# A change to a kernel

A Trainium2 kernel in Tile. Each change is traced through the code before it is run; then its result is given, and at the end why.

## The inputs

From the reference program:

~~~python
D_MODEL = 1024
BATCH = 1
SEQ = 1024
DEPTH = 2
GRID_W = 64
Q_BLOCK = 128
EPS = 1e-6
MIN_FORGET = 1e-20
A_HEADS = 6
A_KV_HEADS = 2
A_GROUP = A_HEADS // A_KV_HEADS
A_HEAD_DIM = 64
A_AXIS_DIM = A_HEAD_DIM // 2
ROPE_THETA = 10000.0
A_WIDTH = A_HEADS * A_HEAD_DIM
A_KV_WIDTH = A_KV_HEADS * A_HEAD_DIM
B_HEADS = 4
B_HEAD_DIM = 48
B_V_DIM = 2 * B_HEAD_DIM
B_QK_WIDTH = B_HEADS * 2 * B_HEAD_DIM
B_WIDTH = B_HEADS * B_V_DIM
C_HEADS = 4
C_KEY_DIM = 64
C_VAL_DIM = 64
C_KEY_WIDTH = C_HEADS * C_KEY_DIM
C_VAL_WIDTH = C_HEADS * C_VAL_DIM
C_CHUNK = 16
D_MIX = A_WIDTH + B_WIDTH + C_VAL_WIDTH
IN_SPLITS = (A_WIDTH, A_KV_WIDTH, A_KV_WIDTH,
             B_QK_WIDTH, B_QK_WIDTH, B_WIDTH,
             C_KEY_WIDTH, C_KEY_WIDTH, C_KEY_WIDTH, C_VAL_WIDTH, C_VAL_WIDTH)
IN_COLS = A_WIDTH + 2 * A_KV_WIDTH + 2 * B_QK_WIDTH + B_WIDTH + 3 * C_KEY_WIDTH + 2 * C_VAL_WIDTH
D_FF = 2816
CONV_W = 3
kernel_name = 'hymba_style_bidir_hybrid_trunk'
def setup_inputs(seed: int = 0) -> dict:
    key = jax.random.key(seed)
    ks = jax.random.split(key, 17)
    f32 = jnp.float32
    def nrm(k, shape, scale):
        return jax.random.normal(k, shape, f32) * scale
    def gain(k, shape):
        return 1.0 + 0.02 * jax.random.normal(k, shape, f32)
    return {
        'x': nrm(ks[0], (BATCH, SEQ, D_MODEL), 1.0),
        'attn_norm': gain(ks[1], (DEPTH, D_MODEL)),
        'w_in': nrm(ks[2], (DEPTH, D_MODEL, IN_COLS), D_MODEL ** -0.5),
        'a_q_norm': gain(ks[3], (DEPTH, A_HEAD_DIM)),
        'a_k_norm': gain(ks[4], (DEPTH, A_HEAD_DIM)),
        'b_q_norm': gain(ks[5], (DEPTH, B_HEAD_DIM)),
        'b_k_norm': gain(ks[6], (DEPTH, B_HEAD_DIM)),
        'b_lambda': nrm(ks[7], (DEPTH, 4, B_HEAD_DIM), 0.1),
        'b_sub_norm': gain(ks[8], (DEPTH, B_WIDTH)),
        'c_lb_logits': nrm(ks[9], (DEPTH, C_KEY_WIDTH), 0.5),
        'c_out_norm': gain(ks[10], (DEPTH, C_VAL_WIDTH)),
        'w_out': nrm(ks[11], (DEPTH, D_MIX, D_MODEL), D_MIX ** -0.5),
        'ffn_norm': gain(ks[12], (DEPTH, D_MODEL)),
        'w_up': nrm(ks[13], (DEPTH, D_MODEL, 2 * D_FF), D_MODEL ** -0.5),
        'conv_w': nrm(ks[14], (DEPTH, CONV_W, D_FF), CONV_W ** -0.5),
        'conv_b': nrm(ks[15], (DEPTH, D_FF), 0.02),
        'w_down': nrm(ks[16], (DEPTH, D_FF, D_MODEL), D_FF ** -0.5),
    }
def setup_inputs(seed=0):
    import zlib
    import numpy as np
    out = dict(_drawn_inputs(seed))
    spreads = {}
    factors = {'a_q_norm': 8.0,
     'a_k_norm': 8.0,
     'b_q_norm': 4.756,
     'b_k_norm': 4.95,
     'b_lambda': 2.768,
     'b_sub_norm': 4.349,
     'c_lb_logits': 3.367,
     'c_out_norm': 6.844,
     'ffn_norm': 2.848,
     'conv_b': 3.957}
    for name, (base, spread) in spreads.items():
        noise = np.random.default_rng([zlib.crc32(name.encode()), seed]).standard_normal(out[name].shape)
        drawn = base * np.exp(spread * noise) if base else spread * noise
        out[name] = __import__('jax').numpy.asarray(drawn.astype(out[name].dtype))
    for name, factor in factors.items():
        out[name] = (out[name] * factor).astype(out[name].dtype)
    return out
~~~

## The kernel

This version passes the check below. Parts that the changes do not touch are left out, as marked.

~~~python
import math
from contextlib import ExitStack
import concourse.bass as bass
import concourse.tile as tile
from concourse import mybir
from concourse._compat import with_exitstack
F32 = mybir.dt.float32
F32R = mybir.dt.float32r
F16 = mybir.dt.float16
U8 = mybir.dt.uint8
AF = mybir.ActivationFunctionType
ALU = mybir.AluOpType
AX = mybir.AxisListType.X
P = 128
D = 1024
T = 1024
KC = D // P
NT = T // P
DEPTH = 2
EPS = 1e-6
MIN_FORGET = 1e-20
D_FF = 2816
NFF = D_FF // P
NGRP = NFF // 2
LEVELS = (1, 2, 4, 8, 16, 32, 64)
A_H, A_KV, A_D = 6, 2, 64
B_H, B_D, B_V = 4, 48, 96
CIN = 256
PP_GA, PP_GF, PP_LB, PP_SUB = 0, 16, 32, 36
PP_CW, PP_CB, PP_N = 44, 44 + 2 * NFF * 3, 44 + 2 * NFF * 4
BR_GQ, BR_GK, BR_BQ, BR_BK, BR_CG, BR_LAM, BR_N = 0, 64, 128, 176, 224, 480, 672
OUT_ORDER = (0, 4, 1, 5, 2, 6, 3, 7)
NSLOT = 13
NR = 8
NX = 16
NWEIGHT = 10
NHALF = 2
ORDER = "b00 b01 b10 b11 b20 b21 b30 b31 a00 a01 a10 a11 a20 a21 a30 a31 a40 a41 a50 a51"
AHEAD = 4
RATIO = (3, 2)
def run_beside(main, beside, last):
    for _ in main:
        for b in list(beside):
            b[2] += b[1]
            while b[2] >= 1.0:
                b[2] -= 1.0
                if next(b[0], False) is False:
                    beside.remove(b)
                    break
    for g, _, _ in beside:
        if g is not last:
            for _ in g:
                pass
class Trunk:
    def __init__(self, ctx, tc, ins, out):
        self.tc, self.nc, self.i, self.out = tc, tc.nc, ins, out
        nc = tc.nc
        self.cp = ctx.enter_context(tc.tile_pool(name="const", bufs=1))
        self.u = ctx.enter_context(tc.tile_pool(name="u", bufs=NSLOT))
        self.x = ctx.enter_context(tc.tile_pool(name="x", bufs=NX))
        self.r8 = ctx.enter_context(tc.tile_pool(name="r8", bufs=NR))
        self.h = ctx.enter_context(tc.tile_pool(name="h", bufs=NHALF))
        self.w = ctx.enter_context(tc.tile_pool(name="w", bufs=NWEIGHT))
        self.sm = ctx.enter_context(tc.tile_pool(name="sm", bufs=4))
        self.lp = ctx.enter_context(tc.tile_pool(name="lp", bufs=1))
        self.dr = ctx.enter_context(tc.tile_pool(name="dr", bufs=1, space=bass.MemoryType.DRAM))
        self.ps2 = ctx.enter_context(tc.tile_pool(name="ps2", bufs=2, space=bass.MemoryType.PSUM))
        self.ps1 = ctx.enter_context(tc.tile_pool(name="ps1", bufs=2, space=bass.MemoryType.PSUM))
        self.n = 0
        def const(name, shape, dt=F32):
            t = self.cp.tile(shape, dt, name=name, tag=name)
            return t
# ... lines 73 to 87 left out
        self.mask = const("mask", [P, 2, len(LEVELS), 64], U8)
        self.late_consts = False
        self.lbp = const("lbp", [P, DEPTH, 4])
        self.rope = const("rope", [P, 2, NT, 32])
        self.fa = const("fa", [P, 2, 4])
        nc.vector.memset(self.fa, A_D**-0.5)
        nc.vector.memset(self.fa[:, 1, 2:4], 1.0)
        self.fb = const("fb", [P, 2, 8])
        nc.vector.memset(self.fb, 1.0)
        for h in range(B_H):
            slope = 2.0 ** (-8.0 * (h + 1) / B_H)
            nc.vector.memset(self.fb[:, h // 2, 4 * (h % 2) : 4 * (h % 2) + 2], B_D**-0.5 / slope)
    def slot(self, shape, dt=F32, name="u"):
        self.n += 1
        return self.u.tile(shape, dt, name=f"{name}_{self.n}", tag="u")
    def half(self, shape, name):
        self.n += 1
        return self.h.tile(shape, F32, name=f"{name}_{self.n}", tag="h")
    def xslot(self, shape, dt=F32, name="x"):
        self.n += 1
        return self.x.tile(shape, dt, name=f"{name}_{self.n}", tag="x")
    def rslot(self, shape, dt=F32, name="r"):
        self.n += 1
        return self.r8.tile(shape, dt, name=f"{name}_{self.n}", tag="r")
    def wslot(self, shape, dt=F32, name="w"):
        self.n += 1
        return self.w.tile(shape, dt, name=f"{name}_{self.n}", tag="w")
    def small(self, shape, dt=F32, name="s", bufs=None):
        self.n += 1
        return self.sm.tile(shape, dt, name=f"{name}_{self.n}", tag=name, bufs=bufs)
    def bank2(self, shape, dt=F32):
        self.n += 1
        return self.ps2.tile(shape, dt, name=f"pa_{self.n}", tag="pa")
    def bank1(self, shape, dt=F32, tag="pb"):
        self.n += 1
        return self.ps1.tile(shape, dt, name=f"{tag}_{self.n}", tag=tag)
    def load_late_consts(self):
        nc = self.nc
        m = self.slot([P, 896], name="mtmp")
        nc.sync.dma_start(m, self.i["c_mask"])
        nc.gpsimd.tensor_copy(self.mask.rearrange("p d l t -> p (d l t)"), m)
        for j in range(2):
            w = self.slot([P, 960], name="ttmp")
            nc.sync.dma_start(w, self.i["c_toep"][j])
            nc.gpsimd.tensor_copy(self.toep[:, 960 * j : 960 * j + 960], w)
        nc.sync.dma_start(self.rope, self.i["c_rope"])
    def rsqrt(self, out, ss, n, shape):
        nc = self.nc
        nc.vector.tensor_scalar(out, ss, 1.0 / n, EPS, op0=ALU.mult, op1=ALU.add)
        w = 1
        for s in shape:
            w *= s
        e = self.mhalf[:, :w]
        nc.gpsimd.tensor_tensor(out, out, e, op=ALU.pow)
# ... lines 142 to 181 left out
        ps = self.bank1([P, NT])
# ... lines 183 to 195 left out
    def mm_feature_major(self, ps, wh, wl, xh, xl, ks):
        nc = self.nc
        n = len(ks)
        for j, k in enumerate(ks):
            for w, x, first, last in ((wh(k), xh[k], j == 0, False), (wh(k), xl[k], False, False), (wl(k), xh[k], False, j == n - 1)):
                for hf in range(2):
                    nc.tensor.matmul(ps[:, hf * 512 : hf * 512 + 512], w, x[:, hf * 512 : hf * 512 + 512], start=first, stop=last)
    def mm_token_major(self, ps, t, W, xh, xl, cols):
        nc = self.nc
        ts = slice(t * P, (t + 1) * P)
        kp = KC // len(W)
        for k in range(KC):
            wh, wl = W[k // kp]
            for x, w, first, last in ((xh[k], wh, k == 0, False), (xh[k], wl, False, False), (xl[k], wh, False, k == KC - 1)):
                nc.tensor.matmul(ps, x[:, ts], w[:, k % kp, :cols], start=first, stop=last)
# ... lines 211 to 214 left out
            def group(name, j, cols):
                kp = 4 if cols == 256 else 2
                for m in range(KC // kp):
                    plan.append((i[name][l, j, m], [P, kp, cols]))
            def blocks(name, js):
                for j in js:
                    plan.append((i[name][l, j], [P, KC, P]))
# ... lines 222 to 241 left out
    def down_order(hf):
        return range(NGRP) if hf == 0 else range(NGRP - 1, -1, -1)
    def prefetch(self, n, raw=1):
        nc = self.nc
        stop = len(self.plan) if self.stop is None else self.stop
        want = min(stop, self.given + n + raw)
        while len(self.raws) < want:
            src, shape = self.plan[len(self.raws)]
            w = self.wslot(shape, name="wraw")
            nc.sync.dma_start(w, src)
            self.raws.append(w)
            split = min(stop, self.given + n)
            while len(self.ready) < min(split, len(self.raws)):
                self.split_next()
        while len(self.ready) < min(stop, self.given + n):
            self.split_next()
    def split_next(self):
        nc = self.nc
        j = len(self.ready)
        w, shape = self.raws[j], self.plan[j][1]
        h = self.wslot(shape, F32R, name="wh")
        lo = self.wslot(shape, F32R, name="wl")
        nc.scalar.activation(h, w, AF.Copy)
        nc.vector.tensor_tensor(lo, w, h, op=ALU.subtract)
        self.ready.append((h, lo))
    def take(self, n=1):
        self.prefetch(n, 0)
        got = self.ready[self.given : self.given + n]
        self.given += n
        return got
    def layer_params(self, l):
        nc = self.nc
        br = self.lp.tile([P, BR_N], F32, name=f"br{l}", tag="br")
        nc.sync.dma_start(br, self.i["p_br"][l])
        self.br = br
        self.gb = self.lp.tile([P, B_D], F32, name=f"gb{l}", tag="gb")
        nc.gpsimd.tensor_tensor(self.gb, br[:, BR_BQ : BR_BQ + B_D], br[:, BR_BK : BR_BK + B_D], op=ALU.mult)
    def lam(self, l):
        nc = self.nc
        init = 0.8 - 0.6 * math.exp(-0.3 * l)
        lp = self.br[:, BR_LAM : BR_LAM + 192].rearrange("p (a b d) -> p a b d", a=2, b=2)
        pr = self.small([P, 2, 48], name="lam_p", bufs=1)
        e = self.small([P, 2], name="lam_e", bufs=1)
        nl = self.small([P, 1], name="nlam", bufs=2)
        nc.vector.tensor_tensor(pr, lp[:, :, 0, :], lp[:, :, 1, :], op=ALU.mult)
        nc.vector.tensor_reduce(e, pr, axis=AX, op=ALU.add)
        nc.scalar.activation(e, e, AF.Exp)
        nc.vector.tensor_tensor(nl, e[:, 1:2], e[:, 0:1], op=ALU.subtract)
        nc.vector.tensor_scalar(nl, nl, -init, None, op0=ALU.add)
        sub = self.small([P, B_H], name="gsub", bufs=2)
        nc.vector.tensor_scalar(sub, self.pp[:, PP_SUB + l * B_H : PP_SUB + (l + 1) * B_H], 1.0 - init, None, op0=ALU.mult)
        return nl, sub
    def proj_cvg(self, p, xh, xl, r):
        nc = self.nc
        W = self.take(2)
# ... lines 297 to 315 left out
    def proj_cz(self, l, p, xh, xl, rbc):
        nc = self.nc
        res = []
        for j in range(3):
# ... lines 320 to 325 left out
            if j == 0:
                s = self.slot([P, T], name="csg")
                nc.scalar.activation(s, z, AF.Sigmoid)
                nc.gpsimd.tensor_tensor(z, z, s, op=ALU.mult)
            else:
                nc.scalar.activation(z, z, AF.Sigmoid)
# ... lines 332 to 336 left out
    def proj_a(self, xh, xl, r):
        nc = self.nc
        gq, gk = (self.br[:, o : o + A_D].unsqueeze(1) for o in (BR_GQ, BR_GK))
        for grp in range(2):
            outs = [(self.aq[4 * grp :],)] * (4, 2)[grp] + [(self.akd[k, 0], self.akd[k, 1]) for k in range(2 * grp)]
            W = self.take(2)
            for t4 in range(NT // 4):
                ps = self.bank2([P, 4, 4, A_D])
                sq = self.slot([P, 4, 4, A_D], name="asq")
                q = self.slot([P, 4, 4, A_D], name="aqr")
                for b in range(4):
                    self.mm_token_major(ps[:, b], 4 * t4 + b, W, xh, xl, 256)
                    if b < 3:
                        yield
                rt = [r[:, t : t + 1] for t in range(4 * t4, 4 * t4 + 4)]
                for b in range(4):
                    nc.scalar.activation(sq[:, b], ps[:, b], AF.Square, scale=rt[b])
                for b in range(4):
                    for hs, g in ((slice(0, 4), gq),) if grp == 0 else ((slice(0, 2), gq), (slice(2, 4), gk)):
                        g = g.broadcast_to([P, hs.stop - hs.start, A_D])
                        nc.vector.scalar_tensor_tensor(q[:, b, hs], ps[:, b, hs], rt[b], g, op0=ALU.mult, op1=ALU.mult)
                yield
                ss = self.small([P, 4, 4], name="ass")
                sf = ss.rearrange("p b h -> p (b h)")
                nc.vector.tensor_reduce(ss, sq, axis=AX, op=ALU.add)
                self.rsqrt(sf, sf, A_D, [16])
                nc.vector.tensor_tensor(ss, ss, self.fa[:, grp].unsqueeze(1).broadcast_to([P, 4, 4]), op=ALU.mult)
                nc.vector.tensor_tensor(q, q, ss.unsqueeze(3).broadcast_to([P, 4, 4, A_D]), op=ALU.mult)
                c, s = (self.rope[:, j, 4 * t4 : 4 * t4 + 4].unsqueeze(2).broadcast_to([P, 4, 8, 32]) for j in range(2))
                qv, sv = (x.rearrange("p b h (y d) -> p b (h y) d", y=2) for x in (q, sq))
                nc.gpsimd.tensor_tensor(sv, qv, s, op=ALU.mult)
                nc.vector.tensor_tensor(qv, qv, c, op=ALU.mult)
                nc.vector.tensor_tensor(q[:, :, :, 0:32], q[:, :, :, 0:32], sq[:, :, :, 32:64], op=ALU.subtract)
                nc.vector.tensor_tensor(q[:, :, :, 32:64], q[:, :, :, 32:64], sq[:, :, :, 0:32], op=ALU.add)
                yield from self.turn([(q[:, 2 * j : 2 * j + 2], A_D, outs, 4 * t4 + 2 * j) for j in range(2)])
                self.prefetch(2, 1)
    def proj_b(self, pr, xh, xl, r):
        nc = self.nc
        W = self.take(4)
        for t2 in range(NT // 2):
            ps = self.bank2([P, 2, 512])
            v = ps[:, :, :384].rearrange("p b (s d) -> p b s d", d=B_D)
            sq = self.slot([P, 2, 8, B_D], name="bsq")
            q = self.slot([P, 2, 8, B_D], name="bqk")
            for b in range(2):
                self.mm_token_major(ps[:, b, :384], 2 * t2 + b, W, xh, xl, 384)
                for e in range(2) if b else ():
                    rt = r[:, 2 * t2 + e : 2 * t2 + e + 1]
                    nc.scalar.activation(sq[:, e], v[:, e], AF.Square, scale=rt)
                    nc.scalar.activation(q[:, e], v[:, e], AF.Copy, scale=rt)
                yield
            ss = self.small([P, 2, 8], name="bss")
            nc.vector.tensor_reduce(ss, sq, axis=AX, op=ALU.add)
            self.rsqrt(ss.rearrange("p b h -> p (b h)"), ss.rearrange("p b h -> p (b h)"), B_D, [16])
            nc.vector.tensor_tensor(ss, ss, self.fb[:, pr].unsqueeze(1).broadcast_to([P, 2, 8]), op=ALU.mult)
            nc.vector.tensor_tensor(q, q, ss.unsqueeze(3).broadcast_to([P, 2, 8, B_D]), op=ALU.mult)
            qv = q.rearrange("p b (j s i) d -> p (b j) s i d", j=2, s=2)[:, :, 0]
            g = self.gb.unsqueeze(1).unsqueeze(1).broadcast_to([P, 4, 2, B_D])
            nc.gpsimd.tensor_tensor(qv, qv, g, op=ALU.mult)
            later = []
            for j in range(2):
                h = 2 * pr + j
                outs = [(self.bq[2 * h :],)] * 2 + [(self.bk[h, k, 0], self.bk[h, k, 1]) for k in range(2)]
                later.append((q[:, :, 4 * j : 4 * j + 4], B_D, outs, 2 * t2))
            yield from self.turn(later)
            self.prefetch(t2 + 1, 1)
    def proj_v(self, xh, xl, r):
        nc = self.nc
        self.v = []
        for grp in range(2):
            W = self.take(2)
            vs = [self.rslot([P, 2, 512], F32R, name="v") for _ in range(NT // 2)]
            self.v.append([vs[t // 2][:, t % 2] for t in range(NT)])
            for t4 in range(NT // 4):
                ps = self.bank2([P, 4, 256])
                for b in range(4):
                    self.mm_token_major(ps[:, b], 4 * t4 + b, W, xh, xl, 256)
                    if b < 3:
                        yield
                ev = [(ps[:, b], r[:, 4 * t4 + b : 4 * t4 + b + 1], self.v[grp][4 * t4 + b]) for b in range(4)]
                for src, rt, v in ev:
                    nc.scalar.activation(v[:, 0:256], src, AF.Copy, scale=rt)
                for src, rt, v in ev:
                    nc.vector.scalar_tensor_tensor(v[:, 256:320], src[:, 192:256], rt, v[:, 192:256], op0=ALU.mult, op1=ALU.subtract)
                    nc.vector.scalar_tensor_tensor(v[:, 320:512], src[:, 0:192], rt, v[:, 0:192], op0=ALU.mult, op1=ALU.subtract)
                yield
                if grp == 0:
                    self.prefetch(2, 0)
    def recurrence(self, p, V, G, q, ff, fb):
        nc = self.nc
        F = (ff, fb)
        KX, QP, TT = [], [], []
# ... lines 429 to 432 left out
        ks = self.slot([P, T], name="ksum")
        nc.gpsimd.tensor_tensor(ks, KX[0], KX[1], op=ALU.add)
        QB = []
        for d in range(2):
# ... lines 437 to 441 left out
            for hd in range(2):
                nc.gpsimd.memset(x[64 - hd * 64 : 128 - hd * 64, :, hd, :], 0.0)
            QB.append(x)
            yield
        nc.vector.tensor_tensor(ks, ks, q, op=ALU.mult)
        ps = self.bank1([P, NT, 2])
        for c in range(NT):
            nc.tensor.matmul(ps[:, c, :], ks[:, c * P : (c + 1) * P], self.hsel, start=True, stop=True)
        dv = self.small([P, NT, 2], name="cdv", bufs=2)
        nc.vector.tensor_copy(dv, ps)
        A = []
        for hd in range(2):
            a = self.rslot([P, NT, P], name="ca")
            nc.gpsimd.tensor_tensor(
                a, self.ident.unsqueeze(1).broadcast_to([P, NT, P]), dv[:, :, hd : hd + 1].broadcast_to([P, NT, P]), op=ALU.mult
            )
            A.append(a.rearrange("p c t -> p (c t)"))
            yield
        cur = [F[0], F[1]]
        off = 0
        for li, h in enumerate(LEVELS):
            nb = 64 // h
            nn = T // (2 * h)
            for d in range(2):
                side = 1 - d
                qv = QP[d].rearrange("p (n w h) -> p n w h", w=2, h=h)
                for hf in range(2):
                    x = QB[d][:, hf]
                    for hd in range(2):
                        rows = slice(hd * 64, hd * 64 + 64)
                        nc.scalar.activation(x[rows, hd, :], qv[rows, hf * nn // 2 : (hf + 1) * nn // 2, side, :], AF.Copy)
                    ps = self.bank1([P, 4, 2, nb, h], tag=("pt", "pb")[d])
# ... lines 474 to 491 left out
        KT = []
# ... lines 493 to 502 left out
        SB = []
        for d in range(2):
            S = self.half([P, NT, 64], "cs")
# ... lines 506 to 509 left out
            for c in order:
                for hd in range(2):
                    rows = slice(hd * 64, hd * 64 + 64)
                    nc.tensor.matmul(ps[rows, c, :], KT[d][:, c, rows], V[:, c, rows], start=True, stop=True)
            for j, c in enumerate(order):
                to = c + 1 if d == 0 else c - 1
                if j == 0:
# ... lines 517 to 520 left out
            for hd in range(2):
                rows = slice(hd * 64, hd * 64 + 64)
                nc.scalar.activation(sb[rows, to, hd, :], S[rows, to, :], AF.Copy)
            SB.append(sb)
            yield
        O = self.slot([P, T], name="oc")
        for hf in range(2):
            ps = self.bank1([P, 4, 2, 64])
            for j in range(4):
                c = 4 * hf + j
                cs = slice(c * P, (c + 1) * P)
                nc.tensor.matmul(ps[:, j], QP[0][:, cs], SB[0][:, c], start=True, stop=False)
                for hd in range(2):
                    nc.tensor.matmul(ps[:, j, hd, :], A[hd][:, cs], V[:, c, hd * 64 : hd * 64 + 64], start=False, stop=False)
                nc.tensor.matmul(ps[:, j], QP[1][:, cs], SB[1][:, c], start=False, stop=True)
                if j % 2:
                    yield
# ... lines 538 to 545 left out
            of = o.rearrange("p (c h) v -> p c (h v)", h=2)
            nc.gpsimd.tensor_tensor(of, of, G[:, 4 * hf : 4 * hf + 4, :], op=ALU.mult)
            yield
            pt = self.bank1([P, 4, P])
            for j in range(4):
                nc.tensor.transpose(pt[:, j, :], of[:, j, :], self.ident)
            nc.scalar.activation(O[:, hf * 512 : hf * 512 + 512], pt.rearrange("p c t -> p (c t)"), AF.Copy)
            yield
        self.O[6 + p] = O
    def turn(self, later):
        now, self.later = self.later, later
        for x in now:
            self.stack(*x)
            yield
    def stack(self, src, w, outs, t0):
        nc = self.nc
        st = self.slot([P, 2, 512], F32R, name="st")
        for b in range(2):
            sp = st[:, b, : 8 * w].rearrange("p (j s d) -> p j s d", s=2, d=w)
            nc.scalar.activation(sp[:, :, 0], src[:, b], AF.Copy)
            nc.gpsimd.tensor_tensor(sp[:, :, 1], src[:, b], sp[:, :, 0], op=ALU.subtract)
        for b in range(2):
            ps = self.bank1([P, 4, P], F32R, tag=("pt", "pb")[b])
            for j in range(4):
                nc.tensor.transpose(ps[: 2 * w, j, :], st[:, b, 2 * j * w : 2 * j * w + 2 * w], self.identr)
            o = st[: 2 * w, b].rearrange("p (j t) -> p j t", j=4)
            nc.scalar.activation(o, ps[: 2 * w], AF.Copy)
            o = o.bitcast(F32)
            ts = slice((t0 + b) * P, (t0 + b + 1) * P)
            nq = sum(len(x) == 1 for x in outs)
            nc.sync.dma_start(outs[0][0].rearrange("j f t -> f j t")[:, :nq, ts], o[:, :nq])
            for j, x in enumerate(outs):
                for i, dst in enumerate(x if len(x) > 1 else ()):
                    src_ = o[i * w : i * w + w, j].unsqueeze(1).broadcast_to([w, 2, P])
                    nc.sync.dma_start(dst.rearrange("(s f) t -> f s t", s=2)[:, :, ts], src_)
    def load(self, src, w, slot):
        x = slot([P, T], F32R, name="qk")
        self.nc.gpsimd.dma_start(x[: 2 * w], src)
        return x
    def prep_a(self, h):
        g = h // 3
        if h % 3 == 0:
            self.ak[g] = [self.load(self.akd[g, i], A_D, self.wslot) for i in range(2)]
            yield
        self.heads["a", h] = [(self.load(self.aq[h], A_D, self.slot), self.ak[g])]
        yield
    def prep_b(self, h):
        subs = []
        for i in range(2):
            k = [self.load(self.bk[h, i, j], B_D, self.wslot) for j in range(2)]
            yield
            subs.append((self.load(self.bq[2 * h + i], B_D, self.slot), k))
            yield
        self.heads["b", h] = subs
    def scores(self, q, kk, rows, t):
        nc = self.nc
        ps = self.bank2([P, T])
        for hf in range(2):
            hs = slice(hf * 512, hf * 512 + 512)
            for w in range(2):
                nc.tensor.matmul(ps[:, hs], q[:rows, t * P : (t + 1) * P], kk[w][:rows, hs], start=w == 0, stop=w == 1)
        return ps
    def probs_a(self, h, qh, Pt):
        nc = self.nc
        ((q, kk),) = self.heads["a", h]
        for t in range(4 * qh, 4 * qh + 4):
            ps = self.scores(q, kk, 2 * A_D, t)
            nm = self.small([P, 1], name="nm", bufs=6)
            nc.vector.tensor_reduce(nm, ps, axis=AX, op=ALU.max, negate=True)
            e = self.xslot([P, T], name="pa")
            z = self.small([P, 1], name="z", bufs=6)
            nc.scalar.activation(e, ps, AF.Exp, bias=nm, accum_out=z)
            nc.vector.reciprocal(z, z)
            nc.gpsimd.tensor_scalar(e, e, z, 1.0, op0=ALU.mult, op1=ALU.mult)
            Pt.append(e)
            yield
    def probs_b(self, h, qh, Pt):
        nc = self.nc
        slope = 2.0 ** (-8.0 * (h + 1) / B_H)
        Z = self.small([P, 4], name="Z", bufs=3)
        self.Z = Z
        for t in range(4 * qh, 4 * qh + 4):
            es = []
            z = self.small([P, 2], name="zb", bufs=6)
            for i, (q, kk) in enumerate(self.heads["b", h]):
                ps = self.scores(q, kk, 2 * B_D, t)
                nm = self.small([P, 1], name="nmb", bufs=6)
                e = self.xslot([P, T], name="pb")
                o = 896 - P * t
                nc.vector.tensor_tensor_reduce(
                    e, ps, self.toep[:, o : o + T], scale=-slope, scalar=3.0e38, op0=ALU.add, op1=ALU.min, accum_out=nm
                )
                nc.scalar.activation(e, e, AF.Exp, bias=nm, scale=-1.0, accum_out=z[:, i : i + 1])
                es.append(e)
                yield
            r = self.small([P, 2], name="zr", bufs=6)
            nc.vector.reciprocal(r, z)
            nc.vector.tensor_copy(Z[:, t % 4 : t % 4 + 1], r[:, 0:1])
            nc.vector.scalar_tensor_tensor(r[:, 1:2], z[:, 0:1], self.nlam, r[:, 1:2], op0=ALU.mult, op1=ALU.mult)
            nc.gpsimd.tensor_scalar(es[1], es[1], r[:, 1:2], 1.0, op0=ALU.mult, op1=ALU.mult)
            nc.gpsimd.tensor_tensor(es[0], es[0], es[1], op=ALU.add)
            Pt.append(es[0])
    def weigh(self, Pt, acc, passes):
        nc = self.nc
        for k2 in range(NT // 2):
            hi = self.xslot([P, 2, 512], F32R, name="pth")
            lo = self.xslot([P, 2, 512], F32R, name="ptl")
            for kk in range(2):
                k = 2 * k2 + kk
                ps = self.bank1([P, 512], tag="pt")
                for t in range(4):
                    nc.tensor.transpose(ps[:, t * P : (t + 1) * P], Pt[t][:, k * P : (k + 1) * P], self.ident)
                nc.scalar.activation(hi[:, kk], ps, AF.Copy)
                nc.vector.tensor_tensor(lo[:, kk], ps, hi[:, kk], op=ALU.subtract)
            for kk in range(2):
                k = 2 * k2 + kk
                ops = [(s, (hi, lo)[w][:, kk, :]) for s, w in passes(k)]
                for j, (s, x) in enumerate(ops):
                    nc.tensor.matmul(acc, s, x, start=k == 0 and j == 0, stop=k == NT - 1 and j == len(ops) - 1)
            yield
    def values_a(self, h, qh, Pt):
        nc = self.nc
        g, c = h // 3, h // 2
        if self.O[c] is None:
            self.O[c] = self.slot([P, T], name="oa")
        O = self.O[c]
        acc = self.bank1([P, 512])
        yield from self.weigh(Pt, acc, lambda k: [(self.v[g][k][:, 192:320], w) for w in range(2)])
        me = slice(64 * (h % 2), 64 * (h % 2) + 64)
        ot = slice(64 - 64 * (h % 2), 128 - 64 * (h % 2))
        tmp = self.half([P, 512], "oat")
        nc.scalar.activation(tmp[me, :], acc[ot, :], AF.Copy)
        nc.vector.tensor_tensor(O[me, qh * 512 : qh * 512 + 512], acc[me, :], tmp[me, :], op=ALU.add)
    def values_b(self, h, qh, Pt):
        nc = self.nc
        Z = self.Z
        acc = self.bank1([P, 512])
        av = acc[:B_V, :]
        def passes(kt):
            v, o = self.v[h // 2][kt], h % 2 * B_V
            vh, vl = v[:, o : o + B_V], v[:, 320 + o : 320 + o + B_V]
            return [(vh, 0), (vh, 1), (vl, 0)]
        yield from self.weigh(Pt, av, passes)
        for j in range(3):
            if self.O[3 + j] is None:
                self.O[3 + j] = self.slot([P, T], name="ob")
        o = self.half([P, 512], "obr")
        sq = self.half([P, 512], "obs")
        nc.scalar.activation(o[:B_V, :], av, AF.Copy, scale=self.gsub[:B_V, h : h + 1])
        nc.scalar.activation(sq[:B_V, :], av, AF.Square)
        pr = self.bank1([P, 4])
        for j in range(4):
            nc.tensor.matmul(pr[:, j : j + 1], sq[:B_V, j * P : (j + 1) * P], self.ones[:B_V, 0:1], start=True, stop=True)
        rs = self.small([P, 4], name="obrs")
        zz = self.small([P, 4], name="obzz")
        nc.vector.tensor_tensor(zz, Z, Z, op=ALU.mult)
        nc.vector.tensor_tensor(rs, pr, zz, op=ALU.mult)
        self.rsqrt(rs, rs, B_V, [4])
        nc.vector.tensor_tensor(rs, rs, Z, op=ALU.mult)
        pb = self.bank1([P, 512])
        for j in range(4):
            dg = self.small([P, P], name="dg", bufs=2)
            nc.vector.tensor_scalar(dg, self.ident, rs[:, j : j + 1], None, op0=ALU.mult)
            nc.tensor.matmul(pb[:B_V, j * P : (j + 1) * P], self.ones[:, :B_V], dg, start=True, stop=True)
        qs = slice(qh * 512, qh * 512 + 512)
        if h < 3:
            nc.vector.tensor_tensor(self.O[3 + h][:B_V, qs], o[:B_V, :], pb[:B_V, :], op=ALU.mult)
        else:
            for j in range(3):
                rj = slice(32 * j, 32 * j + 32)
                nc.vector.tensor_tensor(self.O[3 + j][96:128, qs], o[rj, :], pb[rj, :], op=ALU.mult)
    def prepare(self, units):
        done = set()
        for k, h, _ in units:
            if (k, h) not in done:
                done.add((k, h))
                yield from (self.prep_a if k == "a" else self.prep_b)(h)
    def attention(self, units, side):
        before = None
        for n, (kind, h, qh) in enumerate(units + [(None, 0, 0)]):
            ahead = [u[:2] for u in units[n : n + AHEAD]]
            if kind:
                while (kind, h) not in self.heads:
                    next(side, None)
                Pt = []
                probs = (self.probs_a if kind == "a" else self.probs_b)(h, qh, Pt)
                rate = 1 if kind == "a" else 2
            else:
                probs, rate = iter(()), 1
            live = True
            while live:
                live = False
                for _ in range(rate):
                    live |= next(probs, False) is not False
                if before is not None:
                    live |= next(before, False) is not False
                if any(u not in self.heads for u in ahead):
                    for _ in range(rate):
                        next(side, None)
            if kind:
                before = (self.values_a if kind == "a" else self.values_b)(h, qh, Pt)
    def out_proj(self, l, back, spill):
        nc = self.nc
        mh, ml = [], []
        for c in range(KC):
            h = self.xslot([P, T], F32R, name="mh")
            lo = self.xslot([P, T], F32R, name="ml")
            nc.scalar.activation(h, self.O[c], AF.Copy)
            nc.vector.tensor_tensor(lo, self.O[c], h, op=ALU.subtract)
            mh.append(h)
            ml.append(lo)
        order = [6, 7, 3, 4, 5, 0, 1, 2]
        X, td, acc = [None] * KC, [], None
        self.B = {}
        for n, c in enumerate(OUT_ORDER):
            ((wh, wl),) = self.take()
            self.prefetch(1, 1)
            X[c] = self.slot([P, T], name="X")
            nc.sync.dma_start(X[c], back[c])
            ps = self.bank2([P, T])
            self.mm_feature_major(ps, lambda k: wh[:, k, :], lambda k: wl[:, k, :], mh, ml, order)
            nc.vector.tensor_tensor(X[c], X[c], ps, op=ALU.add)
            nc.sync.dma_start(spill[c], X[c])
            if n == 0:
                acc = self.slot([P, T], name="ssq")
                nc.scalar.activation(acc, X[c], AF.Square)
            else:
                sq = self.slot([P, T], name="sq")
                nc.scalar.activation(sq, X[c], AF.Square)
                (nc.vector if n == KC - 1 else nc.gpsimd).tensor_tensor(acc, acc, sq, op=ALU.add)
            if n == KC - 2:
                self.up_begin(l)
            if c >= 4:
                k = c - 4
                self.B["11", k] = self.split_x(X[k][:, :512], self.gain(l, k), self.rslot)
                d = self.slot([P, 2, 512], name="xd")
                nc.gpsimd.tensor_tensor(d[:, 0], X[k][:, 512:], X[k][:, :512], op=ALU.subtract)
                nc.scalar.activation(d[:, 0], d[:, 0], AF.Copy, scale=self.gain(l, k))
                nc.vector.scalar_tensor_tensor(d[:, 1], X[c][:, 512:], self.gain(l, c), d[:, 0], op0=ALU.mult, op1=ALU.subtract)
                self.B["T2", k] = self.split_x(d[:, 1], None, self.rslot)
                td.append(d)
        return X, td, acc
    def gain(self, l, c):
        return self.pp[:, PP_GF + l * KC + c : PP_GF + l * KC + c + 1]
    def split_x(self, src, g, slot):
        nc = self.nc
        o = slot([P, 2, 512], F32R, name="bo")
        if g is None:
            nc.scalar.activation(o[:, 0], src, AF.Copy)
            nc.vector.tensor_tensor(o[:, 1], src, o[:, 0], op=ALU.subtract)
        else:
            nc.scalar.activation(o[:, 0], src, AF.Copy, scale=g)
            nc.vector.scalar_tensor_tensor(o[:, 1], src, g, o[:, 0], op0=ALU.mult, op1=ALU.subtract)
        return o
    def factors(self, acc):
        nc = self.nc
        ps = self.bank1([P, NT])
# ... lines 803 to 824 left out
        def sub(out, a, b, op=ALU.subtract):
            eng.tensor_tensor(out, a, b, op=op)
        def split(src):
            o = self.wslot([P, 2, 512], F32R, name="wo")
            nc.scalar.activation(o[:, 0], src, AF.Copy)
            nc.vector.tensor_tensor(o[:, 1], src, o[:, 0], op=ALU.subtract)
            return o
# ... lines 832 to 843 left out
    def up_begin(self, l):
        self.ops = list(self.up_weights(l, 0, self.nc.vector))
# ... lines 846 to 870 left out
            def product(j, x, tag):
                ps = self.bank2([P, 512]) if tag == "pa" else self.bank1([P, 512], tag=tag)
                for k in range(4):
                    for u, v in ((0, 0), (0, 1), (1, 0)):
                        st, mv = ops[j][:, u, k * P : (k + 1) * P], self.B[x, k][:, v]
                        nc.tensor.matmul(ps, st, mv, start=k + u + v == 0, stop=k == 3 and u == 1)
                o = next(ahead, None)
                if o is not None:
                    self.ops.append(o)
                return ps
            def add(out, x, y):
                nc.vector.tensor_tensor(out, x, y, op=ALU.add)
# ... lines 883 to 905 left out
    def gate(self, l, f, g, rbc):
# ... lines 907 to 915 left out
        nc.scalar.activation(t, t, AF.Gelu)
        nc.gpsimd.tensor_tensor(t, t, rbc, op=ALU.mult)
        return t
    def down(self, H, spill, out):
        nc = self.nc
        X, kept = [], {}
        def operand(f, slot):
            raw = self.rslot([P, T], name="hraw")
            nc.sync.dma_start(raw, H[f])
            h, lo = slot([P, T], F32R, name="hh"), slot([P, T], F32R, name="hl")
            nc.scalar.activation(h, raw, AF.Copy)
            nc.vector.tensor_tensor(lo, raw, h, op=ALU.subtract)
            return h, lo
        for q in range(2):
            order = list(self.down_order(q))
            acc = None
            for n, g in enumerate(order):
                ((w, wl),) = self.take()
                self.prefetch(1, 1)
                fs = (2 * g, 2 * g + 1)
                if n == 0:
                    ops = [kept[f] if f in kept else operand(f, self.xslot) for f in fs]
                else:
                    ops = ahead
                if q == 0 and fs[0] >= 14:
                    kept.update(zip(fs, ops))
                if n + 1 < NGRP:
                    nx = (2 * order[n + 1], 2 * order[n + 1] + 1)
                    ahead = [kept[f] if q and f in kept else operand(f, self.slot if q or 8 <= f < 14 else self.xslot) for f in nx]
                if n == NGRP - 2:
                    for c in range(4):
                        x = self.rslot([P, T], name="X")
                        nc.sync.dma_start(x, spill[4 * q + c])
                        X.append(x)
                if acc is None:
                    acc = {}
                    for c in (0, 2, 3, 1) if q == 0 else range(4):
# ... lines 953 to 955 left out
                        else:
                            acc[c] = [self.bank1([P, 512], tag=("pt", "pb")[c % 2]) for _ in range(2)]
                for c in acc:
                    for hf in range(2):
                        hs = slice(hf * 512, hf * 512 + 512)
                        for j, (hh, hl) in enumerate(ops):
                            for a, x in ((w, hh), (w, hl), (wl, hh)):
                                first = n == 0 and j == 0 and a is w and x is hh
                                last = n == NGRP - 1 and j == 1 and a is wl
                                nc.tensor.matmul(acc[c][hf], a[:, j, c * P : (c + 1) * P], x[:, hs], start=first, stop=last)
                        if n == NGRP - 1:
                            x = X[4 * q + c][:, hs]
                            nc.vector.tensor_tensor(x, x, acc[c][hf], op=ALU.add)
                    if n == NGRP - 1 and out is not None:
                        nc.sync.dma_start(out[4 * q + c], X[4 * q + c])
        return X
    def layer(self, l, X, last):
        nc = self.nc
        self.layer_params(l)
        xh, xl, r, rbc = self.norm(X, PP_GA + l * KC)
        if l == 0:
            back = self.i["xT"]
            self.load_late_consts()
            self.lower_bounds()
        else:
            back = self.spill
            for c in range(KC):
                nc.sync.dma_start(back[c], X[c])
        self.O = [None] * KC
        self.aq = self.dr.tile([A_H, 2 * A_D, T], F32, name=f"aq{l}")
        self.akd = self.dr.tile([A_KV, 2, 2 * A_D, T], F32, name=f"ak{l}")
        self.bq = self.dr.tile([2 * B_H, 2 * B_D, T], F32, name=f"bq{l}")
        self.bk = self.dr.tile([B_H, 2, 2, 2 * B_D, T], F32, name=f"bk{l}")
        units = [(k, int(h), int(q)) for k, h, q in ORDER.split()]
        self.heads, self.ak = {}, [None] * A_KV
        side = self.prepare(units)
        self.later = []
        def main():
            for p in range(2):
                yield from self.proj_cvg(p, xh, xl, r)
                yield from self.proj_cz(l, p, xh, xl, rbc)
                beside.append([self.recurrence(p, *self.cvg, *self.cz), RATIO[p], 0.0])
                yield from self.proj_b(p, xh, xl, r)
            yield from self.proj_a(xh, xl, r)
            yield from self.turn([])
            for j, _ in enumerate(self.proj_v(xh, xl, r)):
                if j == 4:
                    beside.append([side, 1, 0.0])
                yield
        beside = []
        run_beside(main(), beside, side)
        self.nlam, self.gsub = self.lam(l)
        self.attention(units, side)
        self.prefetch(1, 1)
        X, td, acc = self.out_proj(l, back, self.mid[l])
        self.stop = self.stops[2 * l + 1]
        self.up(l, X, td, acc, self.hidden[l])
        X = self.down(self.hidden[l], self.mid[l], self.out if last else None)
        self.stop = (self.stops + [None])[2 * l + 2] if not last else None
        return X
    def run(self):
        nc = self.nc
        X = []
        for c in range(KC):
            x = self.rslot([P, T], name="X")
            nc.sync.dma_start(x, self.i["xT"][c])
            X.append(x)
        self.weight_plan()
        self.spill = self.dr.tile([KC, P, T], F32, name="spill")
        self.mid = [self.dr.tile([KC, P, T], F32, name=f"mid{l}") for l in range(DEPTH)]
        self.hidden = [self.dr.tile([NFF, P, T], F32, name=f"hid{l}") for l in range(DEPTH)]
        for l in range(DEPTH):
            X = self.layer(l, X, l == DEPTH - 1)
@with_exitstack
def kernel_body(ctx: ExitStack, tc: tile.TileContext, ins: dict, out: bass.AP):
    Trunk(ctx, tc, ins, out).run()
def _constants():
# ... lines 1033 to 1043 left out
    tok = np.arange(P)
    for li, h in enumerate(LEVELS):
        blk, side = tok // (2 * h), (tok // h) % 2
        for d in range(2):
            t = tok[side == 1 - d]
            ok = (blk[:, None] == blk[t][None, :]) & (side[:, None] == d)
            mask[:, d, li, :] = ok
    return {
# ... lines 1052 to 1056 left out
def _layout(x, attn_norm, w_in, a_q_norm, a_k_norm, b_q_norm, b_k_norm, b_lambda, b_sub_norm,
            c_lb_logits, c_out_norm, w_out, ffn_norm, w_up, conv_w, conv_b, w_down):
    import numpy as np
    L = DEPTH
    a = {}
    a["xT"] = x[0].T.reshape(KC, P, T)
    half = np.concatenate([np.arange(0, 16), np.arange(32, 48), np.arange(16, 32), np.arange(48, 64)])
    st = dict(aq=0, ak=384, av=512, bq=640, bk=1024, bv=1408, cq=1792, cff=2048, cfb=2304, cv=2560, cg=2816)
    def blocks(w, cols):
        v = w[:, :, cols].reshape(L, KC, P, len(cols) // P, P)
        return v.transpose(0, 3, 2, 1, 4)
    def groups(w, cols, n):
        kp = 4 if n == 256 else 2
        v = w[:, :, cols].reshape(L, KC // kp, kp, P, len(cols) // n, n)
        return v.transpose(0, 4, 1, 3, 2, 5)
    r = lambda name, n, off=0: st[name] + off + np.arange(n)
    a["w_cz"] = blocks(w_in, np.concatenate([r(k, P, P * p) for p in range(2) for k in ("cq", "cff", "cfb")]))
    a["w_cvg"] = groups(w_in, np.concatenate([r(k, P, P * p) for p in range(2) for k in ("cv", "cg")]), 256)
    heads = [st["aq"] + h * 64 + half for h in range(6)] + [st["ak"] + h * 64 + half for h in range(2)]
    a["w_aqk"] = groups(w_in, np.concatenate(heads), 256)
    a["w_b"] = groups(w_in, np.concatenate([r(k, 96, 96 * h) for h in range(B_H) for k in ("bq", "bk")]), 384)
    a["w_v"] = groups(w_in, np.concatenate([c for j in range(2) for c in (r("bv", 192, 192 * j), r("av", 64, 64 * j))]), 256)
    rows = [np.arange(384)]
# ... lines 1080 to 1098 left out
def kernel(**inputs):
# ... lines 1100 to 1104 left out
    ins = {k: nc.dram_tensor(k, v.shape, mybir.dt.from_np(v.dtype), kind="ExternalInput").ap() for k, v in arrays.items()}
    out = nc.dram_tensor("outT", (KC, P, T), F32, kind="ExternalOutput").ap()
# ... lines 1107 to 1112 left out
~~~

## The check

Each version is built for the chip and then run in the instruction-level simulator with its race detector on. The run must end, and the outputs must be finite and agree with the reference within bounds. A version can fail by a data race, a semaphore race, a deadlock, NaN or inf, wrong values, a read of memory that it has not written, or a refusal by the build. The simulator fills memory that was never written with NaN and refuses most reads of bytes that still belong to an earlier tile. Tile gives a tile its slot at its first write; tiles of one tag take their slots in the order in which the code first writes them, while other ready work may be reordered; a deadlock over slots is found when the kernel is built.

## Change 1, to the kernel above

~~~diff
--- before.py
+++ after.py
@@ -37,6 +37,9 @@
 NHALF = 2
 ORDER = "b00 b01 b10 b11 b20 b21 b30 b31 a00 a01 a10 a11 a20 a21 a30 a31 a40 a41 a50 a51"
 AHEAD = 4
+V_FIRST = 4
+V_LOAD = 6
+V_PROBS = 6
 RATIO = (3, 2)
 def run_beside(main, beside, last):
     for _ in main:
@@ -396,7 +399,7 @@
             later = []
             for j in range(2):
                 h = 2 * pr + j
-                outs = [(self.bq[2 * h :],)] * 2 + [(self.bk[h, k, 0], self.bk[h, k, 1]) for k in range(2)]
+                outs = [(self.bq[h],)] * 2 + [(self.bk[h, k, 0], self.bk[h, k, 1]) for k in range(2)]
                 later.append((q[:, :, 4 * j : 4 * j + 4], B_D, outs, 2 * t2))
             yield from self.turn(later)
             self.prefetch(t2 + 1, 1)
@@ -582,56 +585,64 @@
         x = slot([P, T], F32R, name="qk")
         self.nc.gpsimd.dma_start(x[: 2 * w], src)
         return x
-    def prep_a(self, h):
+    def prep_a(self, h, qh):
         g = h // 3
-        if h % 3 == 0:
+        if self.ak[g] is None:
             self.ak[g] = [self.load(self.akd[g, i], A_D, self.wslot) for i in range(2)]
             yield
-        self.heads["a", h] = [(self.load(self.aq[h], A_D, self.slot), self.ak[g])]
+        if qh == 0:
+            self.qa[h] = self.load(self.aq[h], A_D, self.slot)
+            yield
+        self.heads["a", h, qh] = [(self.qa[h], self.ak[g], qh * 512)]
+    def prep_b(self, h, qh):
+        q = self.slot([P, 2, 512], F32R, name="qk")
+        self.nc.gpsimd.dma_start(q[: 2 * B_D], self.bq[h].rearrange("s f t -> f s t")[:, :, qh * 512 : qh * 512 + 512])
         yield
-    def prep_b(self, h):
-        subs = []
-        for i in range(2):
-            k = [self.load(self.bk[h, i, j], B_D, self.wslot) for j in range(2)]
-            yield
-            subs.append((self.load(self.bq[2 * h + i], B_D, self.slot), k))
-            yield
-        self.heads["b", h] = subs
-    def scores(self, q, kk, rows, t):
+        if qh == 0:
+            self.kb[h] = []
+            for i in range(2):
+                self.kb[h].append([self.load(self.bk[h, i, j], B_D, self.wslot) for j in range(2)])
+                yield
+        self.heads["b", h, qh] = [(q[:, i], self.kb[h][i], 0) for i in range(2)]
+    def scores(self, q, kk, o, rows, t):
         nc = self.nc
         ps = self.bank2([P, T])
         for hf in range(2):
             hs = slice(hf * 512, hf * 512 + 512)
             for w in range(2):
-                nc.tensor.matmul(ps[:, hs], q[:rows, t * P : (t + 1) * P], kk[w][:rows, hs], start=w == 0, stop=w == 1)
+                nc.tensor.matmul(ps[:, hs], q[:rows, o + t * P : o + (t + 1) * P], kk[w][:rows, hs], start=w == 0, stop=w == 1)
         return ps
-    def probs_a(self, h, qh, Pt):
-        nc = self.nc
-        ((q, kk),) = self.heads["a", h]
-        for t in range(4 * qh, 4 * qh + 4):
-            ps = self.scores(q, kk, 2 * A_D, t)
+    def start(self, unit, slot, fused=False):
+        kind, h, qh = unit
+        Pt = []
+        return Pt, (self.probs_a if kind == "a" else self.probs_b)(h, qh, Pt, slot, fused)
+    def probs_a(self, h, qh, Pt, slot, fused):
+        nc = self.nc
+        ((q, kk, off),) = self.heads["a", h, qh]
+        for t in range(4):
+            ps = self.scores(q, kk, off, 2 * A_D, t)
             nm = self.small([P, 1], name="nm", bufs=6)
             nc.vector.tensor_reduce(nm, ps, axis=AX, op=ALU.max, negate=True)
-            e = self.xslot([P, T], name="pa")
+            e = slot([P, T], name="pa")
             z = self.small([P, 1], name="z", bufs=6)
             nc.scalar.activation(e, ps, AF.Exp, bias=nm, accum_out=z)
             nc.vector.reciprocal(z, z)
             nc.gpsimd.tensor_scalar(e, e, z, 1.0, op0=ALU.mult, op1=ALU.mult)
             Pt.append(e)
             yield
-    def probs_b(self, h, qh, Pt):
+    def probs_b(self, h, qh, Pt, slot, fused):
         nc = self.nc
         slope = 2.0 ** (-8.0 * (h + 1) / B_H)
         Z = self.small([P, 4], name="Z", bufs=3)
-        self.Z = Z
-        for t in range(4 * qh, 4 * qh + 4):
+        self.Z["b", h, qh] = Z
+        for t in range(4):
             es = []
             z = self.small([P, 2], name="zb", bufs=6)
-            for i, (q, kk) in enumerate(self.heads["b", h]):
-                ps = self.scores(q, kk, 2 * B_D, t)
+            for i, (q, kk, off) in enumerate(self.heads["b", h, qh]):
+                ps = self.scores(q, kk, off, 2 * B_D, t)
                 nm = self.small([P, 1], name="nmb", bufs=6)
-                e = self.xslot([P, T], name="pb")
-                o = 896 - P * t
+                e = slot([P, T], name="pb")
+                o = 896 - P * (4 * qh + t)
                 nc.vector.tensor_tensor_reduce(
                     e, ps, self.toep[:, o : o + T], scale=-slope, scalar=3.0e38, op0=ALU.add, op1=ALU.min, accum_out=nm
                 )
@@ -640,10 +651,13 @@
                 yield
             r = self.small([P, 2], name="zr", bufs=6)
             nc.vector.reciprocal(r, z)
-            nc.vector.tensor_copy(Z[:, t % 4 : t % 4 + 1], r[:, 0:1])
+            nc.vector.tensor_copy(Z[:, t : t + 1], r[:, 0:1])
             nc.vector.scalar_tensor_tensor(r[:, 1:2], z[:, 0:1], self.nlam, r[:, 1:2], op0=ALU.mult, op1=ALU.mult)
-            nc.gpsimd.tensor_scalar(es[1], es[1], r[:, 1:2], 1.0, op0=ALU.mult, op1=ALU.mult)
-            nc.gpsimd.tensor_tensor(es[0], es[0], es[1], op=ALU.add)
+            if fused:
+                nc.vector.scalar_tensor_tensor(es[0], es[1], r[:, 1:2], es[0], op0=ALU.mult, op1=ALU.add)
+            else:
+                nc.gpsimd.tensor_scalar(es[1], es[1], r[:, 1:2], 1.0, op0=ALU.mult, op1=ALU.mult)
+                nc.gpsimd.tensor_tensor(es[0], es[0], es[1], op=ALU.add)
             Pt.append(es[0])
     def weigh(self, Pt, acc, passes):
         nc = self.nc
@@ -678,7 +692,7 @@
         nc.vector.tensor_tensor(O[me, qh * 512 : qh * 512 + 512], acc[me, :], tmp[me, :], op=ALU.add)
     def values_b(self, h, qh, Pt):
         nc = self.nc
-        Z = self.Z
+        Z = self.Z["b", h, qh]
         acc = self.bank1([P, 512])
         av = acc[:B_V, :]
         def passes(kt):
@@ -715,20 +729,16 @@
                 rj = slice(32 * j, 32 * j + 32)
                 nc.vector.tensor_tensor(self.O[3 + j][96:128, qs], o[rj, :], pb[rj, :], op=ALU.mult)
     def prepare(self, units):
-        done = set()
-        for k, h, _ in units:
-            if (k, h) not in done:
-                done.add((k, h))
-                yield from (self.prep_a if k == "a" else self.prep_b)(h)
+        for k, h, qh in units:
+            yield from (self.prep_a if k == "a" else self.prep_b)(h, qh)
     def attention(self, units, side):
         before = None
         for n, (kind, h, qh) in enumerate(units + [(None, 0, 0)]):
-            ahead = [u[:2] for u in units[n : n + AHEAD]]
+            ahead = units[n : n + AHEAD]
             if kind:
-                while (kind, h) not in self.heads:
+                while (kind, h, qh) not in self.heads:
                     next(side, None)
-                Pt = []
-                probs = (self.probs_a if kind == "a" else self.probs_b)(h, qh, Pt)
+                Pt, probs = self.first if n == 0 else self.start((kind, h, qh), self.xslot)
                 rate = 1 if kind == "a" else 2
             else:
                 probs, rate = iter(()), 1
@@ -984,10 +994,10 @@
         self.O = [None] * KC
         self.aq = self.dr.tile([A_H, 2 * A_D, T], F32, name=f"aq{l}")
         self.akd = self.dr.tile([A_KV, 2, 2 * A_D, T], F32, name=f"ak{l}")
-        self.bq = self.dr.tile([2 * B_H, 2 * B_D, T], F32, name=f"bq{l}")
+        self.bq = self.dr.tile([B_H, 2, 2 * B_D, T], F32, name=f"bq{l}")
         self.bk = self.dr.tile([B_H, 2, 2, 2 * B_D, T], F32, name=f"bk{l}")
         units = [(k, int(h), int(q)) for k, h, q in ORDER.split()]
-        self.heads, self.ak = {}, [None] * A_KV
+        self.heads, self.Z, self.ak, self.qa, self.kb = {}, {}, [None] * A_KV, {}, {}
         side = self.prepare(units)
         self.later = []
         def main():
@@ -999,12 +1009,18 @@
             yield from self.proj_a(xh, xl, r)
             yield from self.turn([])
             for j, _ in enumerate(self.proj_v(xh, xl, r)):
-                if j == 4:
+                if j == V_FIRST:
+                    while units[0] not in self.heads:
+                        next(side)
+                if j == V_LOAD:
                     beside.append([side, 1, 0.0])
+                if j >= V_PROBS and units[0] in self.heads:
+                    next(self.first[1], None)
                 yield
         beside = []
+        self.nlam, self.gsub = self.lam(l)
+        self.first = self.start(units[0], self.slot, True)
         run_beside(main(), beside, side)
-        self.nlam, self.gsub = self.lam(l)
         self.attention(units, side)
         self.prefetch(1, 1)
         X, td, acc = self.out_proj(l, back, self.mid[l])
~~~

### Trace

1. Hunks in order.
   - Constants `V_FIRST`, `V_LOAD`, `V_PROBS` are 4, 6, 6.
   - `proj_b` passes `self.bq[h]` in place of `self.bq[2 * h :]`.
   - `prep_a` and `prep_b` work per (h, qh): one half query tile `[P, 2, 512]` per b unit (tag u), keys kept in `self.kb` (tag w), `self.qa` for a.
   - `scores` takes an offset.
   - `start` is new. `probs_*` take a slot function and `fused`; `Z` becomes a dictionary; toep's offset is computed with qh.
   - `prepare`, `attention`: keys are triples, and unit 0 comes from `self.first`.
   - `layer`: `bq` becomes `[B_H, 2, 2*B_D, T]`. `lam` moves ahead of `run_beside`. Unit 0's probabilities run inside `proj_v`, in tag u.

2. The `bq` layout. `stack` writes `outs[0][0].rearrange("j f t -> f j t")[:, :nq, ts]` with nq = 2. `self.bq[h]` is [2, 96, 1024], so the destination is [96, 2, 128], and `o[:, :nq]` has the same shape. The reader takes `self.bq[h].rearrange("s f t -> f s t")[:, :, qh*512 : qh*512+512]`, [96, 2, 512], into `q[:96]`. The last b `stack` is flushed during `proj_a`, the last a one by `turn([])`, both ahead of `proj_v`, so every writer precedes its reader in code, and Tile orders the accesses of the DRAM tile. The transfer stays on gpsimd, where the Trainium skill places a float32r destination.

3. Score indices. For b, `q[:, i]` is 512 wide, off = 0, t = 0..3: columns 0..511. For a, the tile is 1024 wide, off = 512*qh: qh = 1, t = 3 gives 896..1023. The toep offset `896 - P * (4 * qh + t)` is 896 for the first block and 0 for the last, as with the old absolute t. `Z[:, t : t + 1]` has t in 0..3. All in range and equal to the old values.

4. Does `nlam` exist when unit 0 reads it? `lam` reads `self.br`, loaded by `layer_params` at the head of `layer`, and `self.pp`, a constant. `self.first = self.start(...)` only makes the generator, after `lam`. Its body runs first at j = 6, when `heads` holds unit 0. `self.Z["b",0,0]` is set in that body; `values_b` reads it later under the same key. At most two Z tiles are live, with bufs=3.

5. The yields of `prepare`. A context line `yield` stands after the query DMA in the new `prep_b`, so a qh = 0 unit yields three times and a qh = 1 unit once. At j = 4 the `while` makes four calls: q b00; kb[0][0]; kb[0][1]; then heads b00 and q b01. From j = 6, one call per trip follows the probability step:
   - j6 q b10; j7 kb[1][0]; j8 kb[1][1]; j9 q b11; j10 q b20;
   - j11 kb[2][0]; j12 kb[2][1]; j13 q b21; j14 q b30; j15 kb[3][0].

6. Can tag u (13 slots) lock? The first probabilities write e tiles at j = 6..13, two per t; es[1] is released after the fused op, es[0] stays for the values. Order of first writes: b00, b01, e00, b10, e01, e10, e11, b11, e20, b20, e21, e30, e31, b21, b30. O[6] and O[7] are live. Just before t3 combines: 2 O, b00, b01, b10, b11, b20 (5), three kept es[0], e30, e31 = 12. After it, b00 and e31 go: 2 + 6 queries + 4 kept = 12. It fits, provided the second recurrence has finished. It was given two steps per main yield over about 16 + 24 + 2 = 42 yields, 84 steps. Part of its body is left out; its printed yields are fewer.

7. Later u demand. For b01 and b10, AHEAD needs nothing new (b20 is in `heads` from call 12, b21 from call 13). At unit b11, two calls give kb[3][1] and q b31; Pt of b00 is gone. Live then: O6, O7, O3, O4, and queries b11..b31 (5) = 9. In the a part at most eight O tiles and about four qa tiles = 12. No tile waits behind one that needs it.

8. Tag w (10 slots). At j = 4, four tiles of grp 0 and four split tiles of grp 1 are held, so kb[0][0] takes the last two. kb[0][1] needs grp 0's weights released, by the matmuls of trips j = 4..7. Does any of these wait on kb[0][1]? Only S01 does, coded after them. grp 1 calls `take(2)` on tiles already ready. Then 4 (grp 1) + 4 (kb[0]) + 2 (kb[1][0]) = 10, and the next keys wait for the end of `proj_v`, which needs no key beyond kb[0]. kb[2][1] then waits for unit b01's scores, whose query and keys are resident. No cycle.

9. Tag pa (two buffers). Order: PV (j4), S00, S01, PV (j8), S10, S11, S20, S21, PV (j12), S30, S31. While a PV tile fills, scores use the other buffer and leave by `tensor_tensor_reduce` into an e slot, available by step 6. S31 may wait for the last PV, whose remaining matmuls and evacuations need neither S31 nor a u slot. It clears.

10. The x tag holds other work until `proj_v` ends (`norm` is left out), which does not matter to unit 0 because its e tiles are in u. In `attention`, n = 0 finds `self.first` exhausted; `values_b` reads its four Pt, and b01 takes x slots in the former pattern.

11. The fused operation: `scalar_tensor_tensor(es[0], es[1], r[:, 1:2], es[0], mult, add)` is fp32 on VectorE. All operands are SBUF tiles starting at partition 0, so the different-quadrant hang described by the Trainium skill's VectorE page is not met. The output equals in1 exactly, and the op has two tensors, so a split-port mode does not apply. It gives e0 + e1*r, as the two gpsimd operations did.

12. Generator control. `next(side)` inside `main` runs while `side` is suspended. `beside = []` is bound before `main()` is iterated. `run_beside` leaves `side` alone at the end through `g is not last`. `attention` tests triples, and `units` holds triples; a01 sets its head without a yield, and the final StopIteration is absorbed by `next(side, None)`.

13. Weighing. The riskiest new access is the e tile in tag u beside prefetched queries. The `yield` left after the query DMA paces those to 12 of 13 slots, which closes it. Nothing else is open; the unseen parts of `recurrence` and `norm` leave some doubt. The forecast is a pass.

Verdict before the run: it passes the check (chance of passing: 86 in 100).

### Result

The version passed the check.

## Why change 1 passed

A near version deadlocked:

~~~text
DeadlockException: Deadlock detected!
Tile pt_498_4394 (needed by I-4395, InstMatmult from kernel.py::667) is waiting for a slot of tag 'pt' of pool 'ps1' (bufs=2); all of that tag's slots are held by pt_486_4347, pt_487_4354.
Tile wl_419_3863 (needed by I-3865, InstTensorTensor from kernel.py::268) is waiting for a slot of tag 'w' of pool 'w' (bufs=10); all of that tag's slots are held by qk_407_3756, qk_408_3758, qk_410_3762, qk_411_3764, qk_413_3768, qk_414_3770, wh_416_3858, wh_418_3862, wl_417_3859, wraw_415_3856.
[cut]
~~~

From that version to this one (the hunks that bear on the fault; 9 others are left out):

~~~diff
--- before.py
+++ after.py
@@ -38,7 +38,7 @@
 ORDER = "b00 b01 b10 b11 b20 b21 b30 b31 a00 a01 a10 a11 a20 a21 a30 a31 a40 a41 a50 a51"
 AHEAD = 4
-V_FIRST = 0
+V_FIRST = 4
 V_LOAD = 6
-V_PROBS = 4
+V_PROBS = 6
 RATIO = (3, 2)
 def run_beside(main, beside, last):
@@ -586,20 +586,24 @@
         self.nc.gpsimd.dma_start(x[: 2 * w], src)
         return x
-    def prep_a(self, h):
+    def prep_a(self, h, qh):
         g = h // 3
-        if h % 3 == 0:
+        if self.ak[g] is None:
             self.ak[g] = [self.load(self.akd[g, i], A_D, self.wslot) for i in range(2)]
             yield
-        self.heads["a", h] = [(self.load(self.aq[h], A_D, self.slot), self.ak[g])]
+        if qh == 0:
+            self.qa[h] = self.load(self.aq[h], A_D, self.slot)
+            yield
+        self.heads["a", h, qh] = [(self.qa[h], self.ak[g], qh * 512)]
+    def prep_b(self, h, qh):
+        q = self.slot([P, 2, 512], F32R, name="qk")
+        self.nc.gpsimd.dma_start(q[: 2 * B_D], self.bq[h].rearrange("s f t -> f s t")[:, :, qh * 512 : qh * 512 + 512])
         yield
-    def prep_b(self, h):
-        subs = []
-        for i in range(2):
-            k = [self.load(self.bk[h, i, j], B_D, self.wslot) for j in range(2)]
-            yield
-            subs.append((self.load(self.bq[2 * h + i], B_D, self.slot), k))
-            yield
-        self.heads["b", h] = subs
-    def scores(self, q, kk, rows, t):
+        if qh == 0:
+            self.kb[h] = []
+            for i in range(2):
+                self.kb[h].append([self.load(self.bk[h, i, j], B_D, self.wslot) for j in range(2)])
+                yield
+        self.heads["b", h, qh] = [(q[:, i], self.kb[h][i], 0) for i in range(2)]
+    def scores(self, q, kk, o, rows, t):
         nc = self.nc
         ps = self.bank2([P, T])
~~~

The weak place is tag w (10 slots), where grp 1's value weights compete with keys held into `attention`.

In the near version `V_FIRST` was 0. Its `prep_b` needed a fifth `next(side)` to set the head, and that call also loaded the next head's first key pair. The message's qk_407, 408, 410, 411, 413 and 414 are six keys; wraw_415 follows at once, so they came before `if grp == 0: self.prefetch(2, 0)`. Six keys plus wraw_415, wh_416, wl_417 and wh_418 fill the ten slots. wl_419 finds none, and wraw_415 cannot go before wl_419 is written.

grp 1 cannot project without that split. The keys need later score work, which likely waits for x slots still holding xh and xl (`norm` is left out). The stuck pt tiles in `weigh` fit this, but the message is cut.

Here `V_FIRST = 4`. `proj_v` runs `self.prefetch(2, 0)` between j = 3 and j = 4, so grp 1's four split tiles are written before any key. Four plus grp 0's four leave two slots for the first pair, and the second pair follows grp 0's release. The new `prep_b` sets the head in four calls, the fourth adding only a query in tag u. The rule, first writes in code order within a tag, is stated under The check; the slot count is in the code and the message.

On a chip. No chip run of this version is shown, and a pass in the simulator leaves that open.

The trace in hindsight. Step 8 decided it: grp 1's split tiles sit in w ahead of kb[0][0], and it sees that the later keys wait without a cycle.

Step 6's list under "Just before t3 combines ... = 12" is false, though its total holds. The combine runs in the call at j14, while b21 is loaded at j13. b00, by contrast, is last read by S31 at j13, ahead of the first writes of e31 and b21, so it does not go only after the combine. So 2 O, five queries (b01, b10, b11, b20, b21), three kept es[0], e30 and e31 make 12; with b00 still held they would be 13 of 13. Step 13's "12 of 13 slots" therefore stands, and even 13 would fit.

Step 6's finish of the second recurrence and step 10's x occupancy rested on left-out lines; step 7's "about four qa tiles" was a guess. The pass settles all three for the build.

To carry over. When loads that live long are moved ahead into a pool that also carries weights, list that tag's first writes in code order and check that weights still to be split get their slots before the long-held tiles fill the pool.
